# A change to a kernel

A Trainium2 kernel in Tile for eight cores. Each change is traced through the code before it is run; then its result is given, and at the end why.

## The inputs

From the reference program:

~~~python
D_MODEL = 1024
BATCH = 1
SEQ = 1024
DEPTH = 1
N_META = 16
HEAD_DIM = 64
N_Q_HEADS = 16
N_KV_HEADS = 4
GQA_GROUP = N_Q_HEADS // N_KV_HEADS
WINDOW = 128
SSM_WIDTH = D_MODEL
SSM_GROUP_CH = 16
SSM_GROUPS = SSM_WIDTH // SSM_GROUP_CH
SSM_STATE = 64
D_FF = -(-8 * D_MODEL // (3 * 256)) * 256
Q_W = N_Q_HEADS * HEAD_DIM
KV_W = N_KV_HEADS * HEAD_DIM
IN_COLS = Q_W + 2 * KV_W + SSM_WIDTH + 2 * D_MODEL
EPS = 1e-6
DT_MIN = 1e-3
DT_MAX = 1e-1
kernel_name = "hybrid_swa_sink_s5_gated_block"
_drawn_inputs = setup_float32
def setup_float32(seed: int = 0) -> dict:
    key = jax.random.key(0)
    ks = jax.random.split(key, 24)
    f32 = jnp.float32
    nrm = lambda k, shape, s: jax.random.normal(k, shape, f32) * s
    gain = lambda k, shape: 1.0 + 0.02 * jax.random.normal(k, shape, f32)
    n_idx = jnp.arange(SSM_STATE, dtype=f32)
    return {
        "x": nrm(ks[0], (BATCH, SEQ, D_MODEL), 1.0),
        "meta_tokens": nrm(ks[1], (N_META, D_MODEL), 1.0),
        "norm_mix": gain(ks[2], (DEPTH, D_MODEL)),
        "w_in": nrm(ks[3], (DEPTH, D_MODEL, IN_COLS), D_MODEL ** -0.5),
        "q_norm": gain(ks[4], (DEPTH, HEAD_DIM)),
        "k_norm": gain(ks[5], (DEPTH, HEAD_DIM)),
        "attn_sinks": nrm(ks[6], (DEPTH, N_Q_HEADS), 0.5),
        "lam_re": -0.5 + nrm(ks[7], (DEPTH, SSM_GROUPS, SSM_STATE), 0.01),
        "lam_im": math.pi * n_idx + nrm(ks[8], (DEPTH, SSM_GROUPS, SSM_STATE), 0.01),
        "log_dt": jax.random.uniform(ks[9], (DEPTH, SSM_GROUPS), f32, math.log(DT_MIN), math.log(DT_MAX)),
        "ssm_b_re": nrm(ks[10], (DEPTH, SSM_GROUPS, SSM_STATE, SSM_GROUP_CH), (2 * SSM_GROUP_CH) ** -0.5),
        "ssm_b_im": nrm(ks[11], (DEPTH, SSM_GROUPS, SSM_STATE, SSM_GROUP_CH), (2 * SSM_GROUP_CH) ** -0.5),
        "ssm_c_re": nrm(ks[12], (DEPTH, SSM_GROUPS, SSM_GROUP_CH, SSM_STATE), (2 * SSM_STATE) ** -0.5),
        "ssm_c_im": nrm(ks[13], (DEPTH, SSM_GROUPS, SSM_GROUP_CH, SSM_STATE), (2 * SSM_STATE) ** -0.5),
        "ssm_d": nrm(ks[14], (DEPTH, SSM_WIDTH), 1.0),
        "w_glu": nrm(ks[15], (DEPTH, SSM_WIDTH, 2 * D_MODEL), SSM_WIDTH ** -0.5),
        "attn_branch_norm": gain(ks[16], (DEPTH, D_MODEL)),
        "ssm_branch_norm": gain(ks[17], (DEPTH, D_MODEL)),
        "w_out": nrm(ks[18], (DEPTH, D_MODEL, D_MODEL), D_MODEL ** -0.5),
        "norm_ffn": gain(ks[19], (DEPTH, D_MODEL)),
        "w_ffn_in": nrm(ks[20], (DEPTH, D_MODEL, 2 * D_FF), D_MODEL ** -0.5),
        "w_ffn_out": nrm(ks[21], (DEPTH, D_FF, D_MODEL), D_FF ** -0.5),
    }
def setup_float32(seed=0):
    import zlib
    import numpy as np
    out = dict(_drawn_inputs(seed))
    spreads = {}
    factors = {'norm_mix': 2.837,
     'q_norm': 6.578,
     'k_norm': 5.64,
     'attn_sinks': 8.0,
     'lam_re': 8.0,
     'ssm_b_re': 2.708,
     'ssm_b_im': 2.736,
     'ssm_c_re': 2.701,
     'ssm_c_im': 2.689,
     'attn_branch_norm': 6.016,
     'ssm_branch_norm': 5.989,
     'norm_ffn': 4.592}
    for name, (base, spread) in spreads.items():
        noise = np.random.default_rng([zlib.crc32(name.encode()), seed]).standard_normal(out[name].shape)
        drawn = base * np.exp(spread * noise) if base else spread * noise
        out[name] = __import__('jax').numpy.asarray(drawn.astype(out[name].dtype))
    for name, factor in factors.items():
        out[name] = (out[name] * factor).astype(out[name].dtype)
    return out
def setup_inputs():
    return {k: jnp.asarray(v).astype(jnp.bfloat16) for k, v in setup_float32(0).items()}
~~~

## The kernel

This version passes the check below. Parts that the changes do not touch are left out, as marked.

~~~python
import math
import ml_dtypes
import numpy as np
from concourse import bass, mybir
from concourse import replica_groups as rg
BF = mybir.dt.bfloat16
F32 = mybir.dt.float32
I32 = mybir.dt.int32
ACTF = mybir.ActivationFunctionType
ALU = mybir.AluOpType
AX = mybir.AxisListType
ALL8 = ("core_a", "core_b", "hbm")
G8 = [list(range(8))]
EPS = 1e-6
NEG = -1e30
NB = 144
TWO_PI = 2.0 * math.pi
def input_shard_spec():
    g = (None, ALL8, None)
    g4 = (None, ALL8, None, None)
    return {
        "lam_re": g,
        "lam_im": g,
        "log_dt": (None, ALL8),
        "ssm_b_re": g4,
        "ssm_b_im": g4,
        "ssm_c_re": g4,
        "ssm_c_im": g4,
        "ssm_d": (None, ALL8),
        "w_ffn_out": (None, "hbm", None),
    }
def _consts():
    c = np.zeros((128, 808), np.float32)
    q = np.arange(128)[:, None]
# ... lines 35 to 47 left out
    return c.astype(ml_dtypes.bfloat16)
def _route(arm, rank):
    nid = arm.node_id_4 & 1
    src = rg.logical_to_physical_core_id(arm.logical, nid)
    dst = rg.logical_to_physical_core_id(arm.logical - arm.logical % 8 + rank, nid)
    pa = rg.CoreAddress.from_physical(dst)
    return dict(pid=pa.pnc, routing_id=pa.rid, dma_engine_mask=rg.get_dma_mask_from_physical(src, dst))
def mate(arm):
    return _route(arm, (arm.logical % 8) ^ 1)
def root(arm):
    nid = arm.node_id_4 & 1
    first = arm.logical - arm.logical % 8
    phys = [rg.logical_to_physical_core_id(first + r, nid) for r in range(8)]
    total = sum(bin(rg.get_dma_mask_from_physical(p, phys[0])).count("1") for p in phys)
    return _route(arm, 0), total
def kernel(tc, ins, outs):
    nc = tc.nc
    V, S, T, P, SY = nc.vector, nc.scalar, nc.tensor, nc.gpsimd, nc.sync
# ... lines 66 to 73 left out
    ftab = nc.inline_tensor(fl, name="ftab")
    pid_s = nc.sync.partition_id()
    pid_p = nc.gpsimd.partition_id()
# ... lines 77 to 82 left out
    ):
        def psum(tag, shape, dt=F32):
            return ps.tile(shape, dt, tag=tag, name=tag)
        def wchunk(shape, dt=BF):
            return wr.tile(shape, dt, tag="wr", name="wchunk")
        w_in_k = w_in[0].rearrange("(k p) c -> p k c", p=128)
        gate = []
        def load_cols(src_k, c0, n=512, split=4):
            t = wchunk([128, 8, n])
            m = 8 // split
            for b in range(split):
                ks = slice(b * m, b * m + m)
                d = SY.dma_start(out=t[:, ks, :], in_=src_k[:, ks, c0 : c0 + n])
                if gate:
                    tc.add_manual_dep(
                        d.ins, gate.pop().name,
                        mybir.DependencyInfo(mybir.DependencyClass.Sync, mybir.DependencyReason.DATA),
                        reason="the exchange goes first",
                    )
            return t
        xo = cst.tile([128, 1024], BF, name="xo")
        xp = cst.tile([128, 1024], BF, tag="xp", name="xp")
        xm = cst.tile([16, 1024], BF, name="xm")
        con = cst.tile([128, 808], BF, name="con")
        prm0 = cst.tile([8, 128], BF, name="prm0")
        prm = cst.tile([64, 128], BF, name="prm")
        ldt = cst.tile([64, 2], BF, name="ldt")
        V.memset(prm[:], 0.0)
        SY.dma_start(out=xo[:], in_=x[0, bass.ds(pid_s * 128, 128), :])
        S.dma_start(out=con[:], in_=ctab[:, :])
        S.dma_start(out=prm0[:], in_=ins["norm_mix"][0].rearrange("(a b) -> a b", a=8))
        P.dma_start(out=prm[16:20, :], in_=ins["lam_re"][0].rearrange("(i g) p -> i (g p)", i=4))
        P.dma_start(out=prm[20:24, :], in_=ins["lam_im"][0].rearrange("(i g) p -> i (g p)", i=4))
        S.dma_start(out=ldt[32:36, :], in_=ins["log_dt"][0].rearrange("(i g) -> i g", i=4))
        S.dma_start(out=prm[24:25, :], in_=ins["ssm_d"][:, :])
        for r, nm in ((25, "q_norm"), (26, "k_norm")):
            P.dma_start(
                out=prm[r : r + 1, :].rearrange("a (u d) -> a u d", u=2),
                in_=ins[nm][:, :].unsqueeze(1).broadcast_to((1, 2, 64)),
            )
        P.dma_start(out=prm[27:28, :], in_=ftab[bass.ds(pid_p, 1), :])
        S.dma_start(out=xm[:], in_=ins["meta_tokens"][:, :])
        wu = [load_cols(w_in_k, 1536 + 512 * c) for c in range(2)]
        bq = [cst.tile([128, 4, 16], BF, name=f"bq{r}") for r in range(2)]
        cd = [cst.tile([128, 2, 64], BF, name=f"cd{r}") for r in range(2)]
        for r, sfx in enumerate(("re", "im")):
            (P, S)[r].dma_start(
                out=bq[r][:], in_=ins["ssm_b_" + sfx][0].rearrange("(i g) p c -> (g p) i c", i=4)
            )
            (P, S)[r].dma_start(
# ... lines 133 to 136 left out
        SY.dma_start(out=xp[:], in_=x[0, bass.ds(((pid_s + 7) % 8) * 128, 128), :])
        wum = cst.tile([128, 8, 128], BF, name="wum")
        SY.dma_start(out=wum[:], in_=w_in_k[:, :, bass.ds(pid_s * 128 + 1536, 128)])
        snk = cst.tile([1, 16], BF, name="snk")
        P.dma_start(out=snk[:], in_=ins["attn_sinks"][:, :])
        wq = [load_cols(w_in_k, 512 * c) for c in range(2)]
        ident = con[:, 0:128]
        n9 = con[:, 648:657]
        nb = con[:, 657:801]
        idf = cst.tile([128, 128], F32, name="idf")
        V.tensor_copy(idf[:], ident)
        mhalf = cst.tile([128, 16], F32, name="mhalf")
        V.memset(mhalf[:], -0.5)
        def rsqrt(dst, src, eps):
            shp = list(dst.shape)
            v = wk.tile([128, 16], F32, tag="rs_v", name="rs_v")[: shp[0], : shp[1]]
            P.tensor_scalar(v, src, eps, None, ALU.add)
            P.tensor_tensor(dst, v, mhalf[: shp[0], : shp[1]], ALU.pow)
        junk = cst.tile([128, 272], BF, name="junk")
        junk2 = cst.tile([128, 1024], BF, name="junk2")
        pc0 = psum("tp", [128, 8], BF)
        T.transpose(pc0[:], prm0[:], ident[:8, :8])
        gmixt = cst.tile([128, 8], F32, name="gmixt")
        V.tensor_scalar(gmixt[:], pc0[:], 32.0, None, ALU.mult)
        gmix = gmixt[:]
        def norm_T(xt, parts, name):
            ss = cst.tile([128, 1], F32, name="ss" + name)
            S.activation(junk2[:parts, :], xt[:parts, :], ACTF.Square, accum_out=ss[:parts, :])
            rs = cst.tile([128, 1], F32, name="rs" + name)
            rsqrt(rs[:parts, :], ss[:parts, :], 1024 * EPS)
            dgs = cst.tile([128, 2, 128], BF, name="dgs" + name)
            dh, dl = dgs[:parts, 0, :parts], dgs[:parts, 1, :parts]
            V.tensor_scalar(dh, ident[:parts, :parts], rs[:parts, :], None, ALU.mult)
            V.scalar_tensor_tensor(dl, ident[:parts, :parts], rs[:parts, :], dh, ALU.mult, ALU.subtract)
            dst = cst.tile([128, 8, parts], BF, name="xT" + name)
            for c in range(2):
                pt = psum("mm", [128, 4, 128])
                for k in range(4):
                    kk = c * 4 + k
                    for d, dg_ in ((0, dh), (1, dl)):
                        T.matmul(
                            pt[:, k, :parts], lhsT=xt[:parts, kk * 128 : kk * 128 + 128], rhs=dg_,
                            start=(d == 0), stop=(d == 1),
                        )
                V.tensor_tensor(
                    dst[:, c * 4 : c * 4 + 4, :], pt[:, :, :parts],
                    gmix[:, c * 4 : c * 4 + 4].unsqueeze(2).broadcast_to((128, 4, parts)), ALU.mult,
                )
            return dst
        xoT = norm_T(xo, 128, "o")
        us = cst.tile([128, 8, 8, 16], BF, tag="s5", name="us")
        for c2 in range(2):
            pu = psum("mm", [128, 4, 128])
            for c in range(4):
                for k in range(8):
# ... lines 192 to 198 left out
            for c in range(4):
                (S.copy if c % 2 else V.tensor_copy)(
                    us[:, c2 * 4 + c, :, :], pu[:, c, :].rearrange("p (b i) -> p i b", i=8)
                )
        u9 = cst.tile([128, 9, 8, 16], BF, name="u9")
        uT = u9[:, 1:9]
        with tc.collective(replica_groups=G8, shared_outs=[uT], sems=1) as cc:
            (recv,) = cc.sems
            inc = cc.remote_dma_broadcast_einops(
# ... lines 208 to 216 left out
        for nm in ("attn_branch_norm", "ssm_branch_norm", "norm_ffn"):
            t = cst.tile([128, 1024], BF, name="gv" + nm)
            SY.dma_start(out=t[:], in_=ins[nm][0:1, :].broadcast_to((128, 1024)))
            gvs.append(t)
        V.tensor_copy(
            prm[32:36, :].rearrange("i (g p) -> i g p", g=2),
            ldt[32:36, :].unsqueeze(2).broadcast_to((4, 2, 64)),
        )
        pcp = psum("tp", [128, 64], BF)
        T.transpose(pcp[:], prm[:], ident[:64, :64])
        pc = cst.tile([128, 64], F32, name="pc")
        V.tensor_copy(pc[:], pcp[:])
        gg = cst.tile([128, 1], F32, name="gg")
        V.tensor_scalar(gg[:], pc[:, 25:26], pc[:, 26:27], None, ALU.mult)
        lr, li = pc[:, 16:20], pc[:, 20:24]
        dt_ = cst.tile([128, 4], F32, name="dt_")
        S.activation(dt_[:], pc[:, 32:36], ACTF.Exp)
        lrdt = cst.tile([128, 4], F32, name="lrdt")
        V.tensor_tensor(lrdt[:], lr, dt_[:], ALU.mult)
        fcy = cst.tile([128, 4], F32, name="fcy")
        V.scalar_tensor_tensor(fcy[:], li, 1.0 / TWO_PI, dt_[:], ALU.mult, ALU.mult)
        def trig(f4, nvec, n, nm):
            ph = cst.tile([128, 2, 4, n], F32, tag="s1", name="ph")
            ki = cst.tile([128, 2, 4, n], I32, tag="s2", name="ki")
            V.tensor_tensor(
                ph[:, 0], f4.unsqueeze(2).broadcast_to((128, 4, n)),
                nvec.unsqueeze(1).broadcast_to((128, 4, n)), ALU.mult,
            )
            V.tensor_scalar(ph[:, 1], ph[:, 0], 0.25, None, ALU.add)
            V.tensor_copy(ki[:], ph[:])
            V.tensor_tensor(ph[:], ph[:], ki[:], ALU.subtract)
            sc = cst.tile([128, 2, 4, n], F32, tag="s4" if nm == "B" else "sc9", name="sc" + nm)
            S.activation(sc[:], ph[:], ACTF.Sin, scale=6.283184)
            return ph, sc
        ph9, sc9 = trig(fcy[:], n9, 9, "9")
        f8 = cst.tile([128, 4], F32, name="f8")
        V.tensor_copy(f8[:], ph9[:, 0, :, 8])
        _, scB = trig(f8[:], nb, NB, "B")
        mag = cst.tile([128, 4, 9], F32, name="mag")
        V.tensor_tensor(
            mag[:], lrdt[:].unsqueeze(2).broadcast_to((128, 4, 9)),
            n9.unsqueeze(1).broadcast_to((128, 4, 9)), ALU.mult,
        )
        S.activation(mag[:], mag[:], ACTF.Exp)
        pw = cst.tile([128, 2, 4, 9], F32, name="pw")
        V.tensor_tensor(pw[:], sc9[:], mag[:].unsqueeze(1).broadcast_to((128, 2, 4, 9)), ALU.mult)
        r8 = cst.tile([128, 4, 2, NB], F32, tag="s3", name="r8")
        V.tensor_copy(
            r8[:].rearrange("p i r b -> p i (r b)"), mag[:, :, 8:9].broadcast_to((128, 4, 2 * NB))
        )
        V.memset(r8[:, :, :, 0:1], 0.0)
        t4 = [cst.tile([128, 4], F32, name=f"t4{i}") for i in range(6)]
        nr, den, fr, fi, ta, tb = [t[:] for t in t4]
        ni = pw[:, 0, :, 1]
        V.tensor_scalar(nr, pw[:, 1, :, 1], -1.0, None, ALU.add)
        V.tensor_tensor(ta, lr, lr, ALU.mult)
        V.tensor_tensor(tb, li, li, ALU.mult)
        V.tensor_tensor(den, ta, tb, ALU.add)
        V.reciprocal(den, den)
        V.tensor_tensor(ta, nr, lr, ALU.mult)
        V.tensor_tensor(tb, ni, li, ALU.mult)
        V.tensor_tensor(ta, ta, tb, ALU.add)
        V.tensor_tensor(fr, ta, den, ALU.mult)
        V.tensor_tensor(ta, ni, lr, ALU.mult)
        V.tensor_tensor(tb, nr, li, ALU.mult)
        V.tensor_tensor(ta, ta, tb, ALU.subtract)
        V.tensor_tensor(fi, ta, den, ALU.mult)
        bb = cst.tile([128, 2, 4, 16], F32, name="bb")
        tq = [cst.tile([128, 4, 16], F32, name=f"tq{i}") for i in range(4)]
        frb = fr.unsqueeze(2).broadcast_to((128, 4, 16))
        fib = fi.unsqueeze(2).broadcast_to((128, 4, 16))
        P.tensor_tensor(tq[0][:], bq[0][:], frb, ALU.mult)
        P.tensor_tensor(tq[1][:], bq[1][:], fib, ALU.mult)
        P.tensor_tensor(tq[2][:], bq[1][:], frb, ALU.mult)
        P.tensor_tensor(tq[3][:], bq[0][:], fib, ALU.mult)
        P.tensor_tensor(bb[:, 0], tq[0][:], tq[1][:], ALU.subtract)
        P.tensor_tensor(bb[:, 1], tq[2][:], tq[3][:], ALU.add)
        ct = cst.tile([128, 2, 4, 16], F32, name="ct")
        for r in range(2):
            pt = psum("tp", [128, 4, 2, 16], BF)
            T.transpose(
                pt[:].rearrange("p i g c -> p (i g c)"), cd[r][:].rearrange("p a b -> p (a b)"), ident
            )
            for g in range(2):
                V.tensor_copy(ct[64 * g : 64 * g + 64, r], pt[64 * g : 64 * g + 64, :, g, :])
        def powers_times(mat, nt, nm, neg_im):
            d = cst.tile([128, 2, nt, 4, 2, 16], BF, tag="s1" if nm == "b" else "s2", name="pd" + nm)
            P.memset(d[:], 0.0)
            pr = pw[:, 1, :, 0:nt].rearrange("p i t -> p t i").unsqueeze(3).broadcast_to((128, nt, 4, 16))
            pi = pw[:, 0, :, 0:nt].rearrange("p i t -> p t i").unsqueeze(3).broadcast_to((128, nt, 4, 16))
            mr = mat[:, 0].unsqueeze(1).broadcast_to((128, nt, 4, 16))
            mi = mat[:, 1].unsqueeze(1).broadcast_to((128, nt, 4, 16))
            q = [wk.tile([128, 9, 4, 16], F32, tag="pq", name="pq", bufs=4)[:, :nt] for i in range(4)]
            V.tensor_tensor(q[0], pr, mr, ALU.mult)
            V.tensor_tensor(q[1], pi, mi, ALU.mult)
            P.tensor_tensor(q[2], pi, mr, ALU.mult)
            P.tensor_tensor(q[3], pr, mi, ALU.mult)
            for g in range(2):
                sl = slice(64 * g, 64 * g + 64)
                V.tensor_tensor(d[sl, 0, :, :, g, :], q[0][sl], q[1][sl], ALU.subtract)
                if neg_im:
                    for t in range(nt):
                        pass
                    V.scalar_tensor_tensor(
                        d[sl, 1, :, :, g, :].rearrange("p t i c -> p (t i) c"),
                        q[2][sl].rearrange("p t i c -> p (t i) c"), -1.0,
                        q[3][sl].rearrange("p t i c -> p (t i) c"), ALU.mult, ALU.subtract,
                    )
                else:
                    V.tensor_tensor(d[sl, 1, :, :, g, :], q[2][sl], q[3][sl], ALU.add)
            return d
        bd = powers_times(bb, 8, "b", False)
        cad = powers_times(ct, 9, "c", True)
        lb = cst.tile([128, 2, 8, 128], BF, tag="s5", name="lb")
        for r in range(2):
            pt = psum("tp", [128, 8, 128], BF)
            for t in range(8):
                T.transpose(pt[:, t, :], bd[:, r, t].rearrange("p i g c -> p (i g c)"), ident)
            (S.copy if r else V.tensor_copy)(lb[:, r], pt[:])
        pkt = psum("tp", [128, 8, 32])
        for i in range(4):
            for r in range(2):
                T.matmul(
                    pkt[32 * i : 32 * i + 32, :, :],
                    lhsT=bd[:, r, 0, i].rearrange("p g c -> p (g c)"),
                    rhs=cad[:, r, 0:8, i].rearrange("p t g c -> p t (g c)"),
                    start=(r == 0),
                    stop=(r == 1),
                    tile_position=(0, 32 * i),
                )
        kbd = cst.tile([128, 8, 128], BF, name="kbd")
        P.memset(kbd[:], 0.0)
        for i in range(4):
            V.tensor_copy(kbd[32 * i : 32 * i + 32, :, 32 * i : 32 * i + 32], pkt[32 * i : 32 * i + 32])
        dg = cst.tile([128, 128], BF, name="dg")
        V.tensor_scalar(dg[:], ident, pc[:, 24:25], None, ALU.mult)
        xmT = norm_T(xm, 16, "m")
        xpT = norm_T(xp, 128, "p")
        um = u9[:, 0]
        V.memset(um, 0.0)
        pum = psum("mm", [128, 16])
        for k in range(8):
            T.matmul(pum[:], lhsT=wum[:, k, :], rhs=xmT[:, k, :], start=(k == 0), stop=(k == 7))
        V.tensor_copy(um[:, :, 14:16], pum[:].rearrange("p (b i) -> p i b", i=8))
        kT = cst.tile([128, 2, 4, 272], BF, tag="s6", name="kT")
        vs = []
        for nm, xt, parts, c0 in (("p", xpT, 128, 0), ("o", xoT, 128, 128), ("m", xmT, 16, 256)):
# ... lines 364 to 366 left out
            v = cst.tile([parts, 256], BF, name="v" + nm)
            S.copy(v[:], pk[:, 256:512])
            vs.append(v)
            ksq = wk.tile([128, 256], F32, tag="ksq", name="ksq")[:parts, :]
            S.activation(ksq, pk[:, 0:256], ACTF.Square)
            kss = wk.tile([128, 4], F32, tag="kss", name="kss")[:parts, :]
            V.tensor_reduce(kss, ksq.rearrange("p (h d) -> p h d", h=4), AX.X, ALU.add)
            krs = wk.tile([128, 4], F32, tag="krs", name="krs")[:parts, :]
            rsqrt(krs, kss, 64 * EPS)
            kn = wk.tile([128, 4, 2, 64], F32, tag="pq", bufs=4, name="kn")[:parts]
# ... lines 377 to 390 left out
            V.scalar_tensor_tensor(
                kT[:, 1, :, c0 : c0 + parts], pt[:, :, :parts], gg[:], kh, ALU.mult, ALU.subtract
            )
        vp, vo, vm = vs
        pvm = psum("tp", [64, 256], F32)
        T.matmul(pvm[:], lhsT=con[0:16, 384:448], rhs=vm[:], start=True, stop=True)
        vbd = cst.tile([64, 2, 4, 4, 64], BF, name="vbd")
        P.memset(vbd[:], 0.0)
        pv4 = pvm[:].rearrange("p (v d) -> p v d", v=4)
        for g in range(2):
            V.tensor_tensor(
                vbd[:, g, :, 2 * g : 2 * g + 2, :],
                pv4.unsqueeze(2).broadcast_to((64, 4, 2, 64)),
                con[0:64, 512 + 2 * g : 514 + 2 * g].unsqueeze(1).unsqueeze(3).broadcast_to((64, 4, 2, 64)),
                ALU.mult,
            )
        qT = cst.tile([128, 2, 8, 128], BF, name="qT")
        qsq = cst.tile([128, 8, 128], BF, tag="qz", name="qsq")
# ... lines 409 to 425 left out
        qrs = cst.tile([128, 16], F32, name="qrs")
        qss = cst.tile([128, 16], F32, name="qss")
        V.tensor_copy(qss[:], pss[:])
        rsqrt(qrs[:], qss[:], EPS)
        nqrs = cst.tile([128, 16], F32, name="nqrs")
# ... lines 431 to 433 left out
        sink = cst.tile([128, 16], F32, name="sink")
        V.tensor_copy(sink[:], psk[:])
        nsink = cst.tile([128, 16], F32, name="nsink")
        V.tensor_scalar(nsink[:], psk[:], -1.0, None, ALU.mult)
        mask = cst.tile([128, 272], BF, name="mask")
        V.memset(mask[:, 256:272], 0.0)
        V.tensor_scalar(mask[:, 0:128], con[:, 128:256], pc[:, 27:28], None, ALU.add)
        V.tensor_copy(mask[:, 128:256], con[:, 256:384])
        st = cst.tile([128, 4, 2, NB], BF, name="st")
        for i in range(4):
            rows = slice(32 * i, 32 * i + 32)
            px = psum("sc", [128, 2, NB])
            for r in range(2):
                for j in range(8):
# ... lines 448 to 453 left out
            m1 = wk.tile([128, 2, NB], F32, tag="m1", name="m1")
            m2 = wk.tile([128, 2, NB], F32, tag="m2", name="m2")
            xr = wk.tile([128, 2, NB], F32, tag="xr", name="xr")
# ... lines 457 to 460 left out
            ws = wk.tile([128, 2, NB], F32, tag="ws", name="ws")
# ... lines 462 to 465 left out
            m3 = wk.tile([128, 2, NB], F32, tag="m1", name="m3")
            m4 = wk.tile([128, 2, NB], F32, tag="m2", name="m4")
# ... lines 468 to 471 left out
        zs = cst.tile([128, 8, 128], BF, tag="qz", name="zs")
# ... lines 473 to 502 left out
        zT = cst.tile([128, 8, 128], BF, name="zT")
        with tc.collective(replica_groups=G8, shared_outs=[zT[:]], sems=1) as cc:
            (recv,) = cc.sems
            inc = cc.remote_dma_broadcast_einops(
# ... lines 507 to 509 left out
        sg = cst.tile([128, 4, 512], BF, name="sg")
        def gate_cols(c):
            pg = psum("mm", [128, 512])
            for k in range(8):
                T.matmul(pg[:], lhsT=xoT[:, k, :], rhs=wg[c][:, k, :], start=(k == 0), stop=(k == 7))
            th = wk.tile([128, 512], BF, tag="th", name="th")
            S.activation(th[:], pg[:], ACTF.Tanh, scale=0.5)
            g1 = wk.tile([128, 512], BF, tag="g1", name="g1")
            gvc = gvs[c // 2][:, (c % 2) * 512 : (c % 2) * 512 + 512]
            P.tensor_tensor(g1[:], th[:], gvc, ALU.mult)
            P.tensor_tensor(sg[:, c, :], g1[:], gvc, ALU.add)
        attn = cst.tile([128, 16, 64], BF, tag="xp", name="attn")
        nm_ = cst.tile([128, 16], F32, name="nm_")
        sm_ = cst.tile([128, 16], F32, name="sm_")
        ass = cst.tile([128, 4], F32, name="ass")
        mgss = cst.tile([128, 2, 1024], BF, tag="s3", name="mgss")
        mg, ssm = mgss[:, 0], mgss[:, 1]
        for kv in range(4):
            pall = wk.tile([128, 4, 272], BF, tag="pall", name="pall")
# ... lines 529 to 547 left out
            pT = wk.tile([128, 4, 2, 128], BF, tag="pT", name="pT")
# ... lines 549 to 553 left out
            pm = wk.tile([128, 4, 16], BF, tag="pm", name="pm")
# ... lines 555 to 557 left out
            pmT = wk.tile([64, 128], BF, tag="pmT", name="pmT")
            V.tensor_copy(pmT[:], ptm[:])
            po = psum("acc", [128, 4, 64])
            def meta_values(g):
                T.matmul(
                    po[:].rearrange("p h d -> p (h d)"), lhsT=pmT[:],
                    rhs=vbd[:, g, kv].rearrange("p h d -> p (h d)"),
                    start=(g == 0), stop=(g == 1),
                )
# ... lines 567 to 574 left out
            es = wk.tile([128, 4], F32, tag="es", name="es")
# ... lines 576 to 589 left out
        def row_scale(parts_, eps, mul, name):
            n = parts_.shape[-1]
            tot = cst.tile([128, 1], F32, name=name + "t")
            if n == 2:
                P.tensor_tensor(tot[:], parts_[:, 0:1], parts_[:, 1:2], ALU.add)
            else:
                V.tensor_reduce(tot[:], parts_[:], AX.X, ALU.add)
            r = cst.tile([128, 1], F32, name=name + "r")
            rsqrt(r[:], tot[:], eps)
            d = cst.tile([128, 128], BF, name=name + "d")
            V.tensor_scalar(d[:], ident, r[:], mul, ALU.mult, ALU.mult)
            return d
# ... lines 602 to 604 left out
        sss = cst.tile([128, 2], F32, name="sss")
        for hf in range(2):
# ... lines 607 to 609 left out
            th = wk.tile([128, 512], BF, tag="th", name="th")
# ... lines 611 to 619 left out
        def scaled_T(terms, name, tag):
            dst = cst.tile([128, 8, 128], BF, tag=tag, name=name)
# ... lines 622 to 635 left out
        h1 = cst.tile([128, 1024], F32, tag="s1", name="h1")
        hb = cst.tile([128, 1024], BF, tag="s5", name="hb")
        hss = cst.tile([128, 2], F32, name="hss")
# ... lines 639 to 648 left out
        hx = cst.tile([128, 8, 128], BF, name="hx")
# ... lines 650 to 656 left out
        for c in range(6):
# ... lines 658 to 666 left out
            for m in range(n):
# ... lines 668 to 676 left out
                sl = wk.tile([128, 2, 128], BF, tag="sl", name="sl")
# ... lines 678 to 681 left out
        for kc in range(3):
# ... lines 683 to 686 left out
            wfo.append(t)
        def ffn_out(w_, c):
            po = psum("acc", [128, 512])
            for k in range(11):
                T.matmul(
                    po[:], lhsT=aT[:, k, w_, :], rhs=wfo[k // 4][:, k % 4, c * 512 : c * 512 + 512],
                    start=(k == 0), stop=(k == 10),
                )
            return po
        spob = cst.tile([128, 4, 512], BF, tag="s2", name="spob")
        sp, ob = [spob[:, c] for c in range(2)], [spob[:, 2 + c] for c in range(2)]
        rp = [cst.tile([128, 512], BF, name=f"rp{c}") for c in range(2)]
# ... lines 699 to 728 left out
~~~

## The check

Each version is built for the chip and then run in the instruction-level simulator with its race detector on. The run must end, and the outputs must be finite and agree with the reference within bounds. A version can fail by a data race, a semaphore race, a deadlock, NaN or inf, wrong values, a read of memory that it has not written, or a refusal by the build. The simulator fills memory that was never written with NaN and refuses most reads of bytes that still belong to an earlier tile. Tile gives a tile its slot at its first write; tiles of one tag take their slots in the order in which the code first writes them, while other ready work may be reordered; a deadlock over slots is found when the kernel is built.

## Change 1, to the kernel above

~~~diff
--- before.py
+++ after.py
@@ -14,6 +14,7 @@
 EPS = 1e-6
 NEG = -1e30
 NB = 144
+WARM = 14
 TWO_PI = 2.0 * math.pi
 def input_shard_spec():
     g = (None, ALL8, None)
@@ -105,24 +106,33 @@
         xm = cst.tile([16, 1024], BF, name="xm")
         con = cst.tile([128, 808], BF, name="con")
         prm0 = cst.tile([8, 128], BF, name="prm0")
-        prm = cst.tile([64, 128], BF, name="prm")
+        prma = cst.tile([64, 128], BF, name="prma")
+        prmb = cst.tile([8, 128], BF, name="prmb")
         ldt = cst.tile([64, 2], BF, name="ldt")
-        V.memset(prm[:], 0.0)
+        V.memset(prma[:], 0.0)
+        V.memset(prmb[:], 0.0)
+        P.dma_start(out=prma[0:4, :], in_=ins["lam_re"][0].rearrange("(i g) p -> i (g p)", i=4))
         SY.dma_start(out=xo[:], in_=x[0, bass.ds(pid_s * 128, 128), :])
         S.dma_start(out=con[:], in_=ctab[:, :])
+        P.dma_start(out=prma[4:8, :], in_=ins["lam_im"][0].rearrange("(i g) p -> i (g p)", i=4))
         S.dma_start(out=prm0[:], in_=ins["norm_mix"][0].rearrange("(a b) -> a b", a=8))
-        P.dma_start(out=prm[16:20, :], in_=ins["lam_re"][0].rearrange("(i g) p -> i (g p)", i=4))
-        P.dma_start(out=prm[20:24, :], in_=ins["lam_im"][0].rearrange("(i g) p -> i (g p)", i=4))
-        S.dma_start(out=ldt[32:36, :], in_=ins["log_dt"][0].rearrange("(i g) -> i g", i=4))
-        S.dma_start(out=prm[24:25, :], in_=ins["ssm_d"][:, :])
-        for r, nm in ((25, "q_norm"), (26, "k_norm")):
+        P.dma_start(out=ldt[32:36, :], in_=ins["log_dt"][0].rearrange("(i g) -> i g", i=4))
+        P.dma_start(out=prmb[0:1, :], in_=ins["ssm_d"][:, :])
+        for r, nm in ((1, "q_norm"), (2, "k_norm")):
             P.dma_start(
-                out=prm[r : r + 1, :].rearrange("a (u d) -> a u d", u=2),
+                out=prmb[r : r + 1, :].rearrange("a (u d) -> a u d", u=2),
                 in_=ins[nm][:, :].unsqueeze(1).broadcast_to((1, 2, 64)),
             )
-        P.dma_start(out=prm[27:28, :], in_=ftab[bass.ds(pid_p, 1), :])
-        S.dma_start(out=xm[:], in_=ins["meta_tokens"][:, :])
+        P.dma_start(out=prmb[3:4, :], in_=ftab[bass.ds(pid_p, 1), :])
+        pdb = cst.tile([128, 2, 8, 4, 2, 16], BF, tag="s1", name="pdb")
+        pdc = cst.tile([128, 2, 9, 4, 2, 16], BF, tag="s2", name="pdc")
+        kbd = cst.tile([128, 8, 128], BF, name="kbd")
+        vbd = cst.tile([64, 2, 4, 4, 64], BF, name="vbd")
+        V.memset(pdb[:], 0.0)
+        V.memset(pdc[:], 0.0)
+        P.memset(kbd[:], 0.0)
         wu = [load_cols(w_in_k, 1536 + 512 * c) for c in range(2)]
+        SY.dma_start(out=xm[:], in_=ins["meta_tokens"][:, :])
         bq = [cst.tile([128, 4, 16], BF, name=f"bq{r}") for r in range(2)]
         cd = [cst.tile([128, 2, 64], BF, name=f"cd{r}") for r in range(2)]
         for r, sfx in enumerate(("re", "im")):
@@ -151,7 +161,7 @@
             shp = list(dst.shape)
             v = wk.tile([128, 16], F32, tag="rs_v", name="rs_v")[: shp[0], : shp[1]]
             P.tensor_scalar(v, src, eps, None, ALU.add)
-            P.tensor_tensor(dst, v, mhalf[: shp[0], : shp[1]], ALU.pow)
+            return P.tensor_tensor(dst, v, mhalf[: shp[0], : shp[1]], ALU.pow).ins
         junk = cst.tile([128, 272], BF, name="junk")
         junk2 = cst.tile([128, 1024], BF, name="junk2")
         pc0 = psum("tp", [128, 8], BF)
@@ -159,30 +169,38 @@
         gmixt = cst.tile([128, 8], F32, name="gmixt")
         V.tensor_scalar(gmixt[:], pc0[:], 32.0, None, ALU.mult)
         gmix = gmixt[:]
+        last = {}
         def norm_T(xt, parts, name):
             ss = cst.tile([128, 1], F32, name="ss" + name)
-            S.activation(junk2[:parts, :], xt[:parts, :], ACTF.Square, accum_out=ss[:parts, :])
+            last["act"] = S.activation(
+                junk2[:parts, :], xt[:parts, :], ACTF.Square, accum_out=ss[:parts, :]
+            ).ins
             rs = cst.tile([128, 1], F32, name="rs" + name)
-            rsqrt(rs[:parts, :], ss[:parts, :], 1024 * EPS)
+            last["pool"] = rsqrt(rs[:parts, :], ss[:parts, :], 1024 * EPS)
             dgs = cst.tile([128, 2, 128], BF, name="dgs" + name)
             dh, dl = dgs[:parts, 0, :parts], dgs[:parts, 1, :parts]
             V.tensor_scalar(dh, ident[:parts, :parts], rs[:parts, :], None, ALU.mult)
-            V.scalar_tensor_tensor(dl, ident[:parts, :parts], rs[:parts, :], dh, ALU.mult, ALU.subtract)
+            last["dve"] = V.scalar_tensor_tensor(
+                dl, ident[:parts, :parts], rs[:parts, :], dh, ALU.mult, ALU.subtract
+            ).ins
             dst = cst.tile([128, 8, parts], BF, name="xT" + name)
             for c in range(2):
                 pt = psum("mm", [128, 4, 128])
                 for k in range(4):
                     kk = c * 4 + k
                     for d, dg_ in ((0, dh), (1, dl)):
-                        T.matmul(
+                        last["pe"] = T.matmul(
                             pt[:, k, :parts], lhsT=xt[:parts, kk * 128 : kk * 128 + 128], rhs=dg_,
                             start=(d == 0), stop=(d == 1),
-                        )
+                        ).ins
                 V.tensor_tensor(
                     dst[:, c * 4 : c * 4 + 4, :], pt[:, :, :parts],
                     gmix[:, c * 4 : c * 4 + 4].unsqueeze(2).broadcast_to((128, 4, parts)), ALU.mult,
                 )
             return dst
+        warm = psum("acc", [128, 512])
+        for k in range(WARM):
+            T.matmul(warm[:], lhsT=ident, rhs=con[:, 128:640], start=True, stop=True)
         xoT = norm_T(xo, 128, "o")
         us = cst.tile([128, 8, 8, 16], BF, tag="s5", name="us")
         for c2 in range(2):
@@ -197,7 +215,7 @@
                         stop=(k == 7),
                     )
             for c in range(4):
-                (S.copy if c % 2 else V.tensor_copy)(
+                S.copy(
                     us[:, c2 * 4 + c, :, :], pu[:, c, :].rearrange("p (b i) -> p i b", i=8)
                 )
         u9 = cst.tile([128, 9, 8, 16], BF, name="u9")
@@ -218,138 +236,140 @@
             t = cst.tile([128, 1024], BF, name="gv" + nm)
             SY.dma_start(out=t[:], in_=ins[nm][0:1, :].broadcast_to((128, 1024)))
             gvs.append(t)
-        V.tensor_copy(
-            prm[32:36, :].rearrange("i (g p) -> i g p", g=2),
-            ldt[32:36, :].unsqueeze(2).broadcast_to((4, 2, 64)),
-        )
-        pcp = psum("tp", [128, 64], BF)
-        T.transpose(pcp[:], prm[:], ident[:64, :64])
-        pc = cst.tile([128, 64], F32, name="pc")
-        V.tensor_copy(pc[:], pcp[:])
-        gg = cst.tile([128, 1], F32, name="gg")
-        V.tensor_scalar(gg[:], pc[:, 25:26], pc[:, 26:27], None, ALU.mult)
-        lr, li = pc[:, 16:20], pc[:, 20:24]
-        dt_ = cst.tile([128, 4], F32, name="dt_")
-        S.activation(dt_[:], pc[:, 32:36], ACTF.Exp)
-        lrdt = cst.tile([128, 4], F32, name="lrdt")
-        V.tensor_tensor(lrdt[:], lr, dt_[:], ALU.mult)
-        fcy = cst.tile([128, 4], F32, name="fcy")
-        V.scalar_tensor_tensor(fcy[:], li, 1.0 / TWO_PI, dt_[:], ALU.mult, ALU.mult)
-        def trig(f4, nvec, n, nm):
-            ph = cst.tile([128, 2, 4, n], F32, tag="s1", name="ph")
-            ki = cst.tile([128, 2, 4, n], I32, tag="s2", name="ki")
+        with tc.issue_after(last["dve"]), tc.issue_after(last["pool"]), tc.issue_after(last["act"]), tc.issue_after(last["pe"]):
+            V.tensor_copy(
+                prma[32:36, :].rearrange("i (g p) -> i g p", g=2),
+                ldt[32:36, :].unsqueeze(2).broadcast_to((4, 2, 64)),
+            )
+            pca = cst.tile([128, 64], F32, name="pca")
+            pcp = psum("tp", [128, 64], BF)
+            T.transpose(pcp[:], prma[:], ident[:64, :64])
+            V.tensor_copy(pca[:], pcp[:])
+            pcb = cst.tile([128, 8], F32, name="pcb")
+            pcp = psum("tp", [128, 8], BF)
+            T.transpose(pcp[:], prmb[:], ident[:8, :8])
+            V.tensor_copy(pcb[:], pcp[:])
+            gg = cst.tile([128, 1], F32, name="gg")
+            V.tensor_scalar(gg[:], pcb[:, 1:2], pcb[:, 2:3], None, ALU.mult)
+            lr, li = pca[:, 0:4], pca[:, 4:8]
+            dt_ = cst.tile([128, 4], F32, name="dt_")
+            S.activation(dt_[:], pca[:, 32:36], ACTF.Exp)
+            lrdt = cst.tile([128, 4], F32, name="lrdt")
+            V.tensor_tensor(lrdt[:], lr, dt_[:], ALU.mult)
+            fcy = cst.tile([128, 4], F32, name="fcy")
+            V.scalar_tensor_tensor(fcy[:], li, 1.0 / TWO_PI, dt_[:], ALU.mult, ALU.mult)
+            def trig(f4, nvec, n, nm):
+                ph = cst.tile([128, 2, 4, n], F32, tag="s6", name="ph")
+                ki = cst.tile([128, 2, 4, n], I32, tag="sg", name="ki")
+                V.tensor_tensor(
+                    ph[:, 0], f4.unsqueeze(2).broadcast_to((128, 4, n)),
+                    nvec.unsqueeze(1).broadcast_to((128, 4, n)), ALU.mult,
+                )
+                V.tensor_scalar(ph[:, 1], ph[:, 0], 0.25, None, ALU.add)
+                V.tensor_copy(ki[:], ph[:])
+                V.tensor_tensor(ph[:], ph[:], ki[:], ALU.subtract)
+                sc = cst.tile([128, 2, 4, n], F32, tag="s4" if nm == "B" else "sc9", name="sc" + nm)
+                S.activation(sc[:], ph[:], ACTF.Sin, scale=6.283184)
+                return ph, sc
+            ph9, sc9 = trig(fcy[:], n9, 9, "9")
+            f8 = cst.tile([128, 4], F32, name="f8")
+            V.tensor_copy(f8[:], ph9[:, 0, :, 8])
+            _, scB = trig(f8[:], nb, NB, "B")
+            mag = cst.tile([128, 4, 9], F32, name="mag")
             V.tensor_tensor(
-                ph[:, 0], f4.unsqueeze(2).broadcast_to((128, 4, n)),
-                nvec.unsqueeze(1).broadcast_to((128, 4, n)), ALU.mult,
-            )
-            V.tensor_scalar(ph[:, 1], ph[:, 0], 0.25, None, ALU.add)
-            V.tensor_copy(ki[:], ph[:])
-            V.tensor_tensor(ph[:], ph[:], ki[:], ALU.subtract)
-            sc = cst.tile([128, 2, 4, n], F32, tag="s4" if nm == "B" else "sc9", name="sc" + nm)
-            S.activation(sc[:], ph[:], ACTF.Sin, scale=6.283184)
-            return ph, sc
-        ph9, sc9 = trig(fcy[:], n9, 9, "9")
-        f8 = cst.tile([128, 4], F32, name="f8")
-        V.tensor_copy(f8[:], ph9[:, 0, :, 8])
-        _, scB = trig(f8[:], nb, NB, "B")
-        mag = cst.tile([128, 4, 9], F32, name="mag")
-        V.tensor_tensor(
-            mag[:], lrdt[:].unsqueeze(2).broadcast_to((128, 4, 9)),
-            n9.unsqueeze(1).broadcast_to((128, 4, 9)), ALU.mult,
-        )
-        S.activation(mag[:], mag[:], ACTF.Exp)
-        pw = cst.tile([128, 2, 4, 9], F32, name="pw")
-        V.tensor_tensor(pw[:], sc9[:], mag[:].unsqueeze(1).broadcast_to((128, 2, 4, 9)), ALU.mult)
-        r8 = cst.tile([128, 4, 2, NB], F32, tag="s3", name="r8")
-        V.tensor_copy(
-            r8[:].rearrange("p i r b -> p i (r b)"), mag[:, :, 8:9].broadcast_to((128, 4, 2 * NB))
-        )
-        V.memset(r8[:, :, :, 0:1], 0.0)
-        t4 = [cst.tile([128, 4], F32, name=f"t4{i}") for i in range(6)]
-        nr, den, fr, fi, ta, tb = [t[:] for t in t4]
-        ni = pw[:, 0, :, 1]
-        V.tensor_scalar(nr, pw[:, 1, :, 1], -1.0, None, ALU.add)
-        V.tensor_tensor(ta, lr, lr, ALU.mult)
-        V.tensor_tensor(tb, li, li, ALU.mult)
-        V.tensor_tensor(den, ta, tb, ALU.add)
-        V.reciprocal(den, den)
-        V.tensor_tensor(ta, nr, lr, ALU.mult)
-        V.tensor_tensor(tb, ni, li, ALU.mult)
-        V.tensor_tensor(ta, ta, tb, ALU.add)
-        V.tensor_tensor(fr, ta, den, ALU.mult)
-        V.tensor_tensor(ta, ni, lr, ALU.mult)
-        V.tensor_tensor(tb, nr, li, ALU.mult)
-        V.tensor_tensor(ta, ta, tb, ALU.subtract)
-        V.tensor_tensor(fi, ta, den, ALU.mult)
-        bb = cst.tile([128, 2, 4, 16], F32, name="bb")
-        tq = [cst.tile([128, 4, 16], F32, name=f"tq{i}") for i in range(4)]
-        frb = fr.unsqueeze(2).broadcast_to((128, 4, 16))
-        fib = fi.unsqueeze(2).broadcast_to((128, 4, 16))
-        P.tensor_tensor(tq[0][:], bq[0][:], frb, ALU.mult)
-        P.tensor_tensor(tq[1][:], bq[1][:], fib, ALU.mult)
-        P.tensor_tensor(tq[2][:], bq[1][:], frb, ALU.mult)
-        P.tensor_tensor(tq[3][:], bq[0][:], fib, ALU.mult)
-        P.tensor_tensor(bb[:, 0], tq[0][:], tq[1][:], ALU.subtract)
-        P.tensor_tensor(bb[:, 1], tq[2][:], tq[3][:], ALU.add)
-        ct = cst.tile([128, 2, 4, 16], F32, name="ct")
-        for r in range(2):
-            pt = psum("tp", [128, 4, 2, 16], BF)
-            T.transpose(
-                pt[:].rearrange("p i g c -> p (i g c)"), cd[r][:].rearrange("p a b -> p (a b)"), ident
-            )
-            for g in range(2):
-                V.tensor_copy(ct[64 * g : 64 * g + 64, r], pt[64 * g : 64 * g + 64, :, g, :])
-        def powers_times(mat, nt, nm, neg_im):
-            d = cst.tile([128, 2, nt, 4, 2, 16], BF, tag="s1" if nm == "b" else "s2", name="pd" + nm)
-            P.memset(d[:], 0.0)
-            pr = pw[:, 1, :, 0:nt].rearrange("p i t -> p t i").unsqueeze(3).broadcast_to((128, nt, 4, 16))
-            pi = pw[:, 0, :, 0:nt].rearrange("p i t -> p t i").unsqueeze(3).broadcast_to((128, nt, 4, 16))
-            mr = mat[:, 0].unsqueeze(1).broadcast_to((128, nt, 4, 16))
-            mi = mat[:, 1].unsqueeze(1).broadcast_to((128, nt, 4, 16))
-            q = [wk.tile([128, 9, 4, 16], F32, tag="pq", name="pq", bufs=4)[:, :nt] for i in range(4)]
-            V.tensor_tensor(q[0], pr, mr, ALU.mult)
-            V.tensor_tensor(q[1], pi, mi, ALU.mult)
-            P.tensor_tensor(q[2], pi, mr, ALU.mult)
-            P.tensor_tensor(q[3], pr, mi, ALU.mult)
-            for g in range(2):
-                sl = slice(64 * g, 64 * g + 64)
-                V.tensor_tensor(d[sl, 0, :, :, g, :], q[0][sl], q[1][sl], ALU.subtract)
-                if neg_im:
-                    for t in range(nt):
-                        pass
-                    V.scalar_tensor_tensor(
-                        d[sl, 1, :, :, g, :].rearrange("p t i c -> p (t i) c"),
-                        q[2][sl].rearrange("p t i c -> p (t i) c"), -1.0,
-                        q[3][sl].rearrange("p t i c -> p (t i) c"), ALU.mult, ALU.subtract,
+                mag[:], lrdt[:].unsqueeze(2).broadcast_to((128, 4, 9)),
+                n9.unsqueeze(1).broadcast_to((128, 4, 9)), ALU.mult,
+            )
+            S.activation(mag[:], mag[:], ACTF.Exp)
+            pw = cst.tile([128, 2, 4, 9], F32, name="pw")
+            V.tensor_tensor(pw[:], sc9[:], mag[:].unsqueeze(1).broadcast_to((128, 2, 4, 9)), ALU.mult)
+            r8 = cst.tile([128, 4, 2, NB], F32, tag="s3", name="r8")
+            P.tensor_copy(
+                r8[:].rearrange("p i r b -> p i (r b)"), mag[:, :, 8:9].broadcast_to((128, 4, 2 * NB))
+            )
+            P.memset(r8[:, :, :, 0:1], 0.0)
+            t4 = [cst.tile([128, 4], F32, name=f"t4{i}") for i in range(6)]
+            nr, den, fr, fi, ta, tb = [t[:] for t in t4]
+            ni = pw[:, 0, :, 1]
+            V.tensor_scalar(nr, pw[:, 1, :, 1], -1.0, None, ALU.add)
+            V.tensor_tensor(ta, lr, lr, ALU.mult)
+            V.tensor_tensor(tb, li, li, ALU.mult)
+            V.tensor_tensor(den, ta, tb, ALU.add)
+            V.reciprocal(den, den)
+            V.tensor_tensor(ta, nr, lr, ALU.mult)
+            V.tensor_tensor(tb, ni, li, ALU.mult)
+            V.tensor_tensor(ta, ta, tb, ALU.add)
+            V.tensor_tensor(fr, ta, den, ALU.mult)
+            V.tensor_tensor(ta, ni, lr, ALU.mult)
+            V.tensor_tensor(tb, nr, li, ALU.mult)
+            V.tensor_tensor(ta, ta, tb, ALU.subtract)
+            V.tensor_tensor(fi, ta, den, ALU.mult)
+            bb = cst.tile([128, 2, 4, 16], F32, name="bb")
+            tq = [cst.tile([128, 4, 16], F32, name=f"tq{i}") for i in range(4)]
+            frb = fr.unsqueeze(2).broadcast_to((128, 4, 16))
+            fib = fi.unsqueeze(2).broadcast_to((128, 4, 16))
+            P.tensor_tensor(tq[0][:], bq[0][:], frb, ALU.mult)
+            P.tensor_tensor(tq[1][:], bq[1][:], fib, ALU.mult)
+            P.tensor_tensor(tq[2][:], bq[1][:], frb, ALU.mult)
+            P.tensor_tensor(tq[3][:], bq[0][:], fib, ALU.mult)
+            P.tensor_tensor(bb[:, 0], tq[0][:], tq[1][:], ALU.subtract)
+            P.tensor_tensor(bb[:, 1], tq[2][:], tq[3][:], ALU.add)
+            ct = cst.tile([128, 2, 4, 16], F32, name="ct")
+            for r in range(2):
+                pt = psum("tp", [128, 4, 2, 16], BF)
+                T.transpose(
+                    pt[:].rearrange("p i g c -> p (i g c)"), cd[r][:].rearrange("p a b -> p (a b)"), ident
+                )
+                for g in range(2):
+                    V.tensor_copy(ct[64 * g : 64 * g + 64, r], pt[64 * g : 64 * g + 64, :, g, :])
+            def powers_times(mat, nt, nm, neg_im):
+                d = pdb if nm == "b" else pdc
+                pr = pw[:, 1, :, 0:nt].rearrange("p i t -> p t i").unsqueeze(3).broadcast_to((128, nt, 4, 16))
+                pi = pw[:, 0, :, 0:nt].rearrange("p i t -> p t i").unsqueeze(3).broadcast_to((128, nt, 4, 16))
+                mr = mat[:, 0].unsqueeze(1).broadcast_to((128, nt, 4, 16))
+                mi = mat[:, 1].unsqueeze(1).broadcast_to((128, nt, 4, 16))
+                q = [wk.tile([128, 9, 4, 16], F32, tag="pq", name="pq", bufs=4)[:, :nt] for i in range(4)]
+                V.tensor_tensor(q[0], pr, mr, ALU.mult)
+                V.tensor_tensor(q[1], pi, mi, ALU.mult)
+                P.tensor_tensor(q[2], pi, mr, ALU.mult)
+                P.tensor_tensor(q[3], pr, mi, ALU.mult)
+                for g in range(2):
+                    sl = slice(64 * g, 64 * g + 64)
+                    V.tensor_tensor(d[sl, 0, :, :, g, :], q[0][sl], q[1][sl], ALU.subtract)
+                    if neg_im:
+                        for t in range(nt):
+                            pass
+                        V.scalar_tensor_tensor(
+                            d[sl, 1, :, :, g, :].rearrange("p t i c -> p (t i) c"),
+                            q[2][sl].rearrange("p t i c -> p (t i) c"), -1.0,
+                            q[3][sl].rearrange("p t i c -> p (t i) c"), ALU.mult, ALU.subtract,
+                        )
+                    else:
+                        V.tensor_tensor(d[sl, 1, :, :, g, :], q[2][sl], q[3][sl], ALU.add)
+                return d
+            bd = powers_times(bb, 8, "b", False)
+            cad = powers_times(ct, 9, "c", True)
+            lb = cst.tile([128, 2, 8, 128], BF, tag="s5", name="lb")
+            for r in range(2):
+                pt = psum("tp", [128, 8, 128], BF)
+                for t in range(8):
+                    T.transpose(pt[:, t, :], bd[:, r, t].rearrange("p i g c -> p (i g c)"), ident)
+                (S.copy if r else V.tensor_copy)(lb[:, r], pt[:])
+            pkt = psum("tp", [128, 8, 32])
+            for i in range(4):
+                for r in range(2):
+                    T.matmul(
+                        pkt[32 * i : 32 * i + 32, :, :],
+                        lhsT=bd[:, r, 0, i].rearrange("p g c -> p (g c)"),
+                        rhs=cad[:, r, 0:8, i].rearrange("p t g c -> p t (g c)"),
+                        start=(r == 0),
+                        stop=(r == 1),
+                        tile_position=(0, 32 * i),
                     )
-                else:
-                    V.tensor_tensor(d[sl, 1, :, :, g, :], q[2][sl], q[3][sl], ALU.add)
-            return d
-        bd = powers_times(bb, 8, "b", False)
-        cad = powers_times(ct, 9, "c", True)
-        lb = cst.tile([128, 2, 8, 128], BF, tag="s5", name="lb")
-        for r in range(2):
-            pt = psum("tp", [128, 8, 128], BF)
-            for t in range(8):
-                T.transpose(pt[:, t, :], bd[:, r, t].rearrange("p i g c -> p (i g c)"), ident)
-            (S.copy if r else V.tensor_copy)(lb[:, r], pt[:])
-        pkt = psum("tp", [128, 8, 32])
-        for i in range(4):
-            for r in range(2):
-                T.matmul(
-                    pkt[32 * i : 32 * i + 32, :, :],
-                    lhsT=bd[:, r, 0, i].rearrange("p g c -> p (g c)"),
-                    rhs=cad[:, r, 0:8, i].rearrange("p t g c -> p t (g c)"),
-                    start=(r == 0),
-                    stop=(r == 1),
-                    tile_position=(0, 32 * i),
-                )
-        kbd = cst.tile([128, 8, 128], BF, name="kbd")
-        P.memset(kbd[:], 0.0)
-        for i in range(4):
-            V.tensor_copy(kbd[32 * i : 32 * i + 32, :, 32 * i : 32 * i + 32], pkt[32 * i : 32 * i + 32])
-        dg = cst.tile([128, 128], BF, name="dg")
-        V.tensor_scalar(dg[:], ident, pc[:, 24:25], None, ALU.mult)
+            for i in range(4):
+                V.tensor_copy(kbd[32 * i : 32 * i + 32, :, 32 * i : 32 * i + 32], pkt[32 * i : 32 * i + 32])
+            dg = cst.tile([128, 128], BF, name="dg")
+            V.tensor_scalar(dg[:], ident, pcb[:, 0:1], None, ALU.mult)
         xmT = norm_T(xm, 16, "m")
         xpT = norm_T(xp, 128, "p")
         um = u9[:, 0]
@@ -394,7 +414,6 @@
         vp, vo, vm = vs
         pvm = psum("tp", [64, 256], F32)
         T.matmul(pvm[:], lhsT=con[0:16, 384:448], rhs=vm[:], start=True, stop=True)
-        vbd = cst.tile([64, 2, 4, 4, 64], BF, name="vbd")
         P.memset(vbd[:], 0.0)
         pv4 = pvm[:].rearrange("p (v d) -> p v d", v=4)
         for g in range(2):
@@ -437,7 +456,7 @@
         V.tensor_scalar(nsink[:], psk[:], -1.0, None, ALU.mult)
         mask = cst.tile([128, 272], BF, name="mask")
         V.memset(mask[:, 256:272], 0.0)
-        V.tensor_scalar(mask[:, 0:128], con[:, 128:256], pc[:, 27:28], None, ALU.add)
+        V.tensor_scalar(mask[:, 0:128], con[:, 128:256], pcb[:, 3:4], None, ALU.add)
         V.tensor_copy(mask[:, 128:256], con[:, 256:384])
         st = cst.tile([128, 4, 2, NB], BF, name="st")
         for i in range(4):
@@ -507,7 +526,7 @@
                 zT[:], zs[:], remote_sem=recv, rearrange="R P S F -> S P R F"
             )
             cc.wait_inc(recv, inc, acquire=[zT[:]])
-        sg = cst.tile([128, 4, 512], BF, name="sg")
+        sg = cst.tile([128, 4, 512], BF, tag="sg", name="sg")
         def gate_cols(c):
             pg = psum("mm", [128, 512])
             for k in range(8):
~~~

### Trace

1. Hunks in order.
 - `WARM = 14` is added.
 - `prm` splits into `prma` [64,128] and `prmb` [8,128]. The small loads change rows and queues. `pdb` (tag s1), `pdc` (s2), `kbd` and `vbd` are created early. Three of them are zeroed early, and `xm` moves to SY.
 - `rsqrt` returns an instruction, and `norm_T` records four in `last`.
 - Fourteen matmuls go to a PSUM tile `warm`, tag acc.
 - All the `us` copies go to `S.copy`.
 - The S5 setup is wrapped in four `tc.issue_after`. Inside it, `pca`/`pcb` replace `pc`, `ph` and `ki` use tags s6 and sg, `r8` is filled by Pool, and the memsets of the powers and of `kbd` are gone.
 - The `vbd` declaration moves, the mask reads `pcb`, and `sg` gains tag "sg".

2. Is every row still found under its new number? The old rows were 16:20, 20:24, 24, 25, 26, 27 and 32:36.
 - Now `prma[0:4]` is lam_re, `prma[4:8]` is lam_im and `prma[32:36]` is the dt copy. The readers are `lr, li = pca[:, 0:4], pca[:, 4:8]` and `pca[:, 32:36]`.
 - `prmb` row 0 is ssm_d, rows 1 and 2 are the two norms, and row 3 is the flag. The readers are `pcb[:, 0:1]` in `dg`, `pcb[:, 1:2]` and `pcb[:, 2:3]` in `gg`, and `pcb[:, 3:4]` in the mask.
 - All seven printed uses are renamed. A use of `pc` in a left-out line cannot be checked; the old row list has no row without a printed reader.

3. Is unwritten memory transposed? `V.memset(prma[:], 0.0)` covers 64 rows and `V.memset(prmb[:], 0.0)` covers 8. The DMAs to those rows come later in code, so Tile orders the overlapping writes. `T.transpose(pcp[:], prmb[:], ident[:8, :8])` therefore reads rows 4 to 7 as zeros. Output [128,8] bf16 has an even count and unit step, the case in which the Trainium skill on PSUM puts every element at its own address. `ldt` is read only at rows 32:36, both columns, and the DMA fills 4 by 2 there.

4. Start partitions: the vector copy writes `prma[32:36]` from `ldt[32:36]`, both at 32. Rows 1, 2, 3 and 4 are touched only by DMA. Nothing new here starts a compute operand at an odd partition.

5. Are the zero blocks of the powers still there? `pdb` is [128,2,8,4,2,16] and `pdc` has 9 in place of 8, the shapes that the old `d` had for nt 8 and 9. `V.memset(pdb[:], 0.0)` and `V.memset(pdc[:], 0.0)` cover them whole. In `powers_times`, g=0 writes partitions 0:64 with g index 0, and g=1 writes 64:128 with index 1. The off-diagonal halves keep the zero. No other writer of these tiles is printed before `bd` and `cad` are read. `kbd` likewise: `P.memset(kbd[:], 0.0)` precedes the four diagonal copies.

6. Could early occupation of s1 and s2 block another tile? The printed tiles of s1 are now `pdb` then `h1`, and of s2 `pdc` then `spob`. The old users `ph` and `ki` left these tags, so nothing printed needs a slot while the powers are live. Without the retagging, `ph` would have waited on `pdb`, whose products depend on `ph`; with `tag="s6"` and `tag="sg"` that cycle is absent.

7. s6, with one slot as the worst case, takes `ph` for "9", `ph` for "B", then `kT`. The first `ph` has readers in the Sin activation and `V.tensor_copy(f8[:], ph9[:, 0, :, 8])`. Trig B's phases need `f8`, which is made before the second `ph` is first written, so no reader of the first trails the second. `kT` comes after the block. sg takes `ki`, `ki`, `sg`; each `ki` dies at the subtract, and `sg` is written in `gate_cols`, after the second collective. The order holds.

8. Sizes per partition. `ph` and `ki` at n=144 are 2·4·144·4 = 4608 B. `kT` is 2·4·272·2 = 4352, so s6 grows by 256. `sg` is 4096, so its tag grows by 512. s1 falls from 4608 to 4096; s2 stays 4608. `prmb` adds 256 and `pcb` adds 32. The net is about half a KiB. The pool total cannot be formed from the printed lines; the growth is small.

9. Warm matmuls: `lhsT=ident`, `rhs=con[:, 128:640]`, with 512 columns into [128,512] F32, exactly one bank of 2 KiB. `con` is DMA-written to column 808 whole. Each has start and stop set, so nothing accumulates. The tile is never read; later acc tiles are opened by matmuls on the same engine, and the Trainium skill's tensor-engine page says matmuls start and complete in program order. The printed acc users begin with `start` matmuls that clear the bits. The contents built in `_consts` are left out; whatever they are, nobody reads the result.

10. Do the issue edges make a cycle? The edges go from block instructions to the last Square, pow, `dl` and matmul of `norm_T(xo…)`. At entry `last` holds the "o" values, as "m" and "p" come after the block. That norm needs `xo`, `con`, `prm0`, `mhalf` and `gmix`, none made in the block. One suspicion: the vector copy to `pca` waits for a transpose placed after the last norm matmul, which may wait for a "mm" slot freed by a vector multiply. Could the copy stand before that multiply on VectorE? It cannot be scheduled before its producer transpose, which follows the matmul, which, if it waits for that slot, follows the slot release by the multiply. With such a wait, any order respecting the dependencies has multiply, matmul, transpose, copy.

11. Does the exchange meet a cycle through s5? `lb` needs the slot of `us`, which frees when the broadcast has read it. `us` now comes wholly from `S.copy` out of PSUM, legal for ScalarE, bf16 into SBUF. Those copies depend on `pu` matmuls over `xoT` and `wu`, not on the block. Pool instructions in the block wait for `mag`, `bq`, `fr` and `pw`; none waits for `lb`. A broadcast standing behind them on Pool still gets out. The left-out collective lines are unchanged.

12. Pool's new work: `P.tensor_copy(` of `mag[:, :, 8:9]` broadcast to (128, 4, 288) into `r8`, F32. Both are in SBUF, so the ban on PSUM is not touched. The following `P.memset(r8[:, :, :, 0:1], 0.0)` overlaps the copy's output. Each Q7 core serves its own 16 partitions in both, so no partition crosses cores, and Tile tracks the write after write. The readers of `r8` are in left-out lines and get Tile's dependency on the tile.

13. Loads: `ldt`, `prmb[0:1]` and the lam rows go by Pool DMA without cast. `xm` on SY follows the `wu` loads, which take the first free chunks, and its reader `norm_T(xm, 16, "m")` comes later. `vbd` is first written by the kept `P.memset(vbd[:], 0.0)`, so moving the declaration moves no slot.

14. Weighing: no step ended in a fault. The riskiest new access is the early zeroing of `pdb` and `pdc` in tags s1 and s2. It is closed by moving `ph` and `ki` to s6 and sg and by the whole-tile memsets. What remains is the unseen space total, any unseen use of `pc`, and unseen tiles of the shared tags. The forecast is a run that ends with matching values.

Verdict before the run: it passes the check (chance of passing: 88 in 100).

### Result

The version passed the check.

## Why change 1 passed

A near version read memory that it had not written, or went out of bounds:

~~~text
concourse.bass_interp.WorkerFailure: Worker process crashed during simulation: 1 (exit code 1), 2 (exit code 1), 3 (exit code 1), 4 (exit code 1), 5 (exit code 1), 6 (exit code 1), 7 (exit code 1), 8 (exit code 1)
Worker 1 raised RuntimeError: Attempt to read data for sbuf tensor vbd_133 (id: 17) accessed memory that's partially uninitialized
(The other workers' errors are in this exception's `raised`, and on stderr.)
~~~

From that version to this one:

~~~diff
--- before.py
+++ after.py
@@ -415,4 +415,5 @@
         pvm = psum("tp", [64, 256], F32)
         T.matmul(pvm[:], lhsT=con[0:16, 384:448], rhs=vm[:], start=True, stop=True)
+        P.memset(vbd[:], 0.0)
         pv4 = pvm[:].rearrange("p (v d) -> p v d", v=4)
         for g in range(2):
~~~

`vbd` is the tile on which the near version failed. It is [64, 2, 4, 4, 64], 2048 elements per partition. For each `g`, the `V.tensor_tensor` writes only `vbd[:, g, :, 2 * g : 2 * g + 2, :]`, which is 4·2·64 = 512 elements, so the loop fills 1024 of 2048. `meta_values` then passes `vbd[:, g, kv].rearrange("p h d -> p (h d)")` to the matmul: 256 columns, of which 128 belong to the head pair that this `g` never writes. `P.memset(vbd[:], 0.0)` supplies those as zeros and stands in code before the partial writes, so Tile orders both after it.

The near version lacks exactly that line, and its early memsets cover `pdb`, `pdc` and `kbd` but not `vbd`. Its message names `vbd_133` as "partially uninitialized", which fits the half-filled tile; the reading instruction is not named, and is likely the `meta_values` matmul.

The rule is the check's: a matmul's read of its operands must find every byte written. It comes from the section on the check above and from the message. Moving the declaration is harmless because a tile takes its slot at its first write. The off-diagonal blocks of `pdb` and `pdc` need the same zeros, and their early memsets give them. What unwritten bytes would do on the chip was not run.

The trace in hindsight. The forecast was right. Step 13 decided it for `vbd`: "first written by the kept `P.memset(vbd[:], 0.0)`". It used the line only for slot order, though, and did not count that the loop fills 1024 of 2048 elements, so the need for zeros there went unstated; step 5 did that work for `pdb`, `pdc` and `kbd`. Step 4's "touched only by DMA" is false as worded: the whole-tile memsets write rows 1 to 4 and the transposes read them, but those operands start at partition 0, so its conclusion stands. Step 11's Pool list is incomplete: `fi`, `bb` and `ct` also feed those instructions, and none of them needs `lb`. Step 11 rested on left-out collective lines, step 9 partly on left-out acc users. The pass settles the doubts of step 14 about space, an unseen `pc` and the shared tags, as far as build and simulator go.

To carry over. When memsets of block-diagonal tiles are moved or removed, check for each tile that a whole-tile zeroing remains before a read wider than the partial writes; here the matmul reads 256 columns and only 128 are filled.
